# A change to a kernel

A Trainium2 kernel in raw Bass. Each change is traced through the code before it is run; then its result is given, and at the end why.

## The inputs

From the reference program:

~~~python
D_MODEL = 2048
BATCH = 1
SEQ = 256
DEPTH = 2
PLE_DIM = 256
N_BRANCH = 3
BRANCH_W = D_MODEL // 2
W_A = BRANCH_W
S5_GROUP = 16
S5_GROUPS = W_A // S5_GROUP
S5_STATE = 64
S5_DT_MIN = 0.001
S5_DT_MAX = 0.1
W_B = BRANCH_W
HY_ORDER = 2
HY_EMB = 33
HY_FF = 64
HY_DECAY_TARGET = 0.01
HY_FAST_DECAY = 0.3
HY_SLOW_DECAY = 1.5
MLA_HEADS = BRANCH_W // 128
MLA_NOPE = 128
MLA_ROPE = 64
MLA_V = 128
MLA_Q_LORA = D_MODEL // 4
MLA_KV_LORA = D_MODEL // 4
W_C = MLA_HEADS * MLA_V
ROPE_BASE = 10000.0
Q_BLOCK = 128
LN_EPS = 1e-5
RMS_EPS = 1e-6
DEEPNORM_ALPHA = (2 * DEPTH) ** 0.25
DEEPNORM_BETA = (8 * DEPTH) ** -0.25
SPLIT_SIZES = (W_A, W_A, 3 * W_B, W_B, MLA_Q_LORA, MLA_KV_LORA, MLA_ROPE, W_C,
               N_BRANCH * D_MODEL, D_MODEL)
N_IN = sum(SPLIT_SIZES)
kernel_name = "hybrid_s5_hyena_mla_deepnorm_encoder"
~~~

The reference program's inputs, by name, type and shape:

~~~text
x: float32 [1, 256, 2048]
p: float32 [2, 1, 256, 256]
positions: int32 [1, 256]
w_in: float32 [2, 2048, 16448]
s5_lambda_re: float32 [2, 2, 64, 64]
s5_lambda_im: float32 [2, 2, 64, 64]
s5_log_dt: float32 [2, 2, 64]
s5_b_re: float32 [2, 2, 64, 64, 16]
s5_b_im: float32 [2, 2, 64, 64, 16]
s5_c_re: float32 [2, 2, 64, 16, 64]
s5_c_im: float32 [2, 2, 64, 16, 64]
s5_d: float32 [2, 1024]
s5_w_glu: float32 [2, 1024, 1024]
s5_b_glu: float32 [2, 1024]
hy_conv_w: float32 [2, 3, 3072]
hy_conv_b: float32 [2, 3072]
hy_w1: float32 [2, 33, 64]
hy_b1: float32 [2, 64]
hy_w2: float32 [2, 64, 64]
hy_b2: float32 [2, 64]
hy_freq: float32 [2, 2, 64]
hy_w3: float32 [2, 64, 4096]
hy_b3: float32 [2, 4096]
hy_bias: float32 [2, 2, 1024]
mla_q_norm: float32 [2, 512]
mla_w_uq: float32 [2, 512, 1536]
mla_kv_norm: float32 [2, 512]
mla_w_ukv: float32 [2, 512, 2048]
w_lift: float32 [2, 3, 1024, 2048]
w_out: float32 [2, 2048, 2048]
w_ple: float32 [2, 256, 2048]
ln_g: float32 [2, 2048]
ln_b: float32 [2, 2048]
~~~

## The kernel

This version passes the check below. Parts that the changes do not touch are left out, as marked.

~~~python
import math
from contextlib import ExitStack
import numpy as np
import concourse.bass as bass
from concourse import mybir
F32 = mybir.dt.float32
F32R = mybir.dt.float32r
I32 = mybir.dt.int32
ALU = mybir.AluOpType
ACT = mybir.ActivationFunctionType
AX = mybir.AxisListType.X
P = 128
T = 256
D = 2048
# ... lines 15 to 17 left out
WT = W // P
# ... lines 19 to 21 left out
DIRS = 2
PAIRS = 4
COLS = WT * DIRS * PAIRS
CHUNKS = 4
CW = 512
STEP = 4
HOPS = T // STEP
SEG = HOPS + 2
# ... lines 30 to 67 left out
FILLS = {
# ... lines 69 to 73 left out
    "hyc":  [4, 4, 6, 4, 18, 18, 18, 18],
    "lift": [4, 4, 4, 4, 0, 0, 0, 0],
    "ple":  [5, 5, 8, 8, 2, 2, 2, 2],
# ... lines 77 to 83 stand in the diff
def nth(layer, stage, bank, n):
    before = sum(FILLS[s][bank] for s in STAGES[:STAGES.index(stage)])
    return layer * PER_LAYER[bank] + (before + 1) + n
def read_out(layer, stage, bank, n):
    return nth(layer, stage, bank, n) + 1
def columns(*parts):
    at, out = 0, {}
    for name, n in parts:
# ... lines 92 to 103 stand in the diff
    def did(self, ins):
        ins.then_inc(self.sem, 1)
        self.n += 1
    def wait(self, back=0):
        self.eng.wait_ge(self.sem, self.base + (self.n - back))
# ... lines 109 to 118 left out
def trunk(nc, x, blocks, lp, ln, bc, w1, w2, b3, decay, feats, pT, pos, angles, consts, out):
    with ExitStack() as ctx:
        def sb(name, cols, parts=P, dt=F32):
            return ctx.enter_context(nc.sbuf_tensor(name, [parts, cols], dt))
        def sem(name):
            return ctx.enter_context(nc.semaphore(name))
        XX = sb("XX", 2 * DT * T, dt=F32R)
        XH, XL = XX[:, 0:DT * T], XX[:, DT * T:2 * DT * T]
        ring = sb("ring", RING * HALF)
        WH, WL = sb("WH", BLK, dt=F32R), sb("WL", BLK, dt=F32R)
        CON = sb("CON", CP_N)
        PAR = sb("PAR", LP_N)
        LNP = sb("LNP", 2 * DT)
        ANG = sb("ANG", 2)
# ... lines 133 to 139 stand in the diff
        def area(at, n):
            return ARENA[:, at * T:(at + n) * T]
        def parts(name, at, n):
            return nc.alloc_sbuf_tensor_at(name, [P, n * T], F32R, offset=arena_at + at * T * 4)[:]
        def group(buf, i):
            return buf[:, i * 4 * T:(i + 1) * 4 * T]
        def split(ap, n):
            return ap.rearrange("p (n w) -> p n w", n=n)
        def con(name):
            return CON[:, CP[name][0]:CP[name][1]]
# ... lines 150 to 158 left out
        ident, ones, half_pi, token4 = con("ident"), con("ones"), ANG[:, 1:2], con("token4")
# ... lines 160 to 164 left out
        U4 = area(73, 8)
        T1, T2, V = area(65, 4), area(69, 4), area(81, 4)
        SP = area(85, 5)[:, 0:16 * SEG]
        TH, R4, RR = (area(85, 5)[:, 16 * SEG + i * COLS:16 * SEG + (i + 1) * COLS] for i in range(3))
        E, ET, F, M = area(90, 8), area(98, 4), area(102, 10), area(112, 2)
# ... lines 170 to 175 stand in the diff
        LRAW, GRAW = area(65, 3)[:, 0:640], area(68, 3)[:, 0:640]
        PA, PB = area(71, 1), area(72, 1)
        YAH, YAL, SIG = parts("YAH", 73, 8), parts("YAL", 81, 8), area(89, 8)
        SQ = area(121, 8)
        RS = area(113, 2)
        PR = area(71, 2)
# ... lines 182 to 208 left out
        def tiles(buf, at, n, w=T):
            return buf[:, at:at + n * w].rearrange("p (n w) -> p n w", w=w)
        bank = [ctx.enter_context(nc.psum_tensor(f"bank{b}", [P, CW], F32)) for b in range(8)]
        w_loaded = [sem(f"w_loaded{s}") for s in range(RING)]
        w_used = [sem(f"w_used{s}") for s in range(RING)]
        wh_ready = [sem(f"wh_ready{q}") for q in range(4)]
        parts_used = [sem(f"parts_used{q}") for q in range(4)]
        xh_ready, xl_ready = sem("xh_ready"), sem("xl_ready")
        yh_ready, yl_ready = sem("yh_ready"), sem("yl_ready")
        psum_full = [sem(f"psum_full{b}") for b in range(8)]
        psum_free = [sem(f"psum_free{b}") for b in range(8)]
        x_loaded = [sem(f"x_loaded{i}") for i in range(GROUPS)]
        consts_loaded, pos_loaded, params_loaded, bc_loaded = sem("consts_loaded"), sem("pos_loaded"), sem("params_loaded"), sem("bc_loaded")
        setup_step, zeroed, b3_free = sem("setup_step"), sem("zeroed"), sem("b3_free")
        late_loaded = sem("late_loaded")
        b3_loaded, b3_cleared = sem("b3_loaded"), sem("b3_cleared")
        dec_loaded, dec_free = sem("dec_loaded"), sem("dec_free")
        dve_step, act_step = sem("dve_step"), sem("act_step")
        rope_arg, rope_ready = sem("rope_arg"), sem("rope_ready")
# ... lines 228 to 234 stand in the diff
        gelu_ready, z_ready, glu_done = sem("gelu_ready"), sem("z_ready"), sem("glu_done")
        sq_ready, latent_ready, qk_ready = sem("sq_ready"), sem("latent_ready"), sem("qk_ready")
        max_ready, prob_ready = sem("max_ready"), sem("prob_ready")
        arg_ready, hid_ready = sem("arg_ready"), sem("hid_ready")
        taps_ready, abs_ready, ed_ready = sem("taps_ready"), sem("abs_ready"), sem("ed_ready")
        sums_ready = sem("sums_ready")
        z_in, yf_ready, yb_ready = sem("z_in"), sem("yf_ready"), sem("yb_ready")
        direct_ready = sem("direct_ready")
        mix_ready, mixh_ready, ples_ready = sem("mix_ready"), sem("mixh_ready"), sem("ples_ready")
        root_ready = sem("root_ready")
        var_ready, res_ready = sem("var_ready"), sem("res_ready")
        stored = sem("stored")
        u_scratch = nc.dram_tensor("u_scratch", (DEPTH, WT, P, T), F32).ap()
        y_scratch = nc.dram_tensor("y_scratch", (WT, P, T), F32).ap()
        block = ctx.enter_context(nc.Block())
        def load_number(layer, block_, turn=0, per=0):
# ... lines 251 to 253 left out
        def split_number(layer, block_, turn=0, per=0):
# ... lines 255 to 269 left out
        def make_wh(act, half, layer, *which):
            act.wait_ge(w_loaded[slot(which[0], half)], load_number(layer, *which) * 16)
            for q in (2 * half, 2 * half + 1):
                act.wait_ge(parts_used[q], split_number(layer, *which))
                nc.scalar.activation(wh[q], raw(which[0], q), ACT.Copy).then_inc(wh_ready[q], 1)
        def make_wl_quarter(q, layer, *which):
            nc.vector.wait_ge(wh_ready[q], split_number(layer, *which))
            nc.vector.tensor_tensor(wl[q], raw(which[0], q), wh[q].bitcast(F32),
                                    ALU.subtract).then_inc(w_used[slot(which[0], q // 2)], 1)
        def make_wl(eng, vec, layer, *which, halves=(0, 1)):
            for half in halves:
                for q in (2 * half, 2 * half + 1):
                    eng.wait_ge(wh_ready[q], split_number(layer, *which))
                    vec.tensor_tensor(wl[q], raw(which[0], q), wh[q].bitcast(F32),
                                      ALU.subtract).then_inc(w_used[slot(which[0], half)], 1)
        @block.sync
        def _(sp):
            flat = blocks.rearrange("l b h p n -> (l b h) p n")
            for s in (0, 1):
                sp.dma_start(slots[s], flat[s]).then_inc(w_loaded[s], 16)
            for i in range(GROUPS):
                sp.dma_start(group(RES, i), group(x, i)).then_inc(x_loaded[i], 16)
            for s in (2, 3):
                sp.dma_start(slots[s], flat[s]).then_inc(w_loaded[s], 16)
            with sp.Fori(1, DEPTH * HALVES // RING) as turn:
                for s in range(RING):
                    sp.wait_ge(w_used[s], turn * 2)
                    sp.dma_start(slots[s], flat[turn * RING + s]).then_inc(w_loaded[s], 16)
            for s in range(2):
                sp.wait_ge(w_used[s], DEPTH * HALVES // RING * 2)
                sp.dma_start(slots[s], flat[s]).then_inc(w_loaded[s], 16)
            for i in range(GROUPS):
                for b in (2 * i, 2 * i + 1):
                    sp.wait_ge(psum_free[b], read_out(DEPTH - 1, "out", b, 1))
# ... lines 304 to 306 left out
        def _(pool):
# ... lines 308 to 310 left out
            pool.dma_start(PAR[:], lp[0]).then_inc(params_loaded, 16)
            pool.wait_ge(x_loaded[GROUPS - 1], 16)
            pool.dma_start(CON[:], consts).then_inc(consts_loaded, 16)
            pool.sem_inc(y4_free, 1)
            with pool.Fori(0, DEPTH) as layer:
# ... lines 316 to 318 left out
                pool.dma_start(area(49, 16), bc[layer]).then_inc(bc_loaded, 16)
                for m in range(WT):
                    pool.wait_ge(psum_free[m % 2], read_out(layer, "ax", m % 2, m // 2))
# ... lines 322 to 324 left out
                    by_step = u_scratch[layer, m].rearrange("(q g) (t c) -> t g q c", q=PAIRS, t=STEP)
                    for t in range(STEP):
                        pool.dma_start(split(U4[32 * t:32 * t + 32, m * T:(m + 1) * T], PAIRS), by_step[t]).then_inc(u4_loaded, 16)
                with pool.Fori(0, WT) as ct:
                    pool.wait_ge(psum_free[7], read_out(layer, "s5", 7, ct))
# ... lines 330 to 338 stand in the diff
                pool.dma_start(FE[0:33, :], feats).then_inc(late_loaded, 16)
                for c in range(CHUNKS):
                    if c:
                        pool.wait_ge(psum_free[7], read_out(layer, "hyc", 7, hyc((c - 1) // 2, "taps", (c - 1) % 2, 7)))
# ... lines 343 to 347 left out
                    if c == 0:
                        pool.wait_ge(psum_full[5], nth(layer, "mla", 5, 8))
                    elif c == 2:
                        pool.wait_ge(psum_free[7], read_out(layer, "hyc", 7, hyc(0, "inv", 1, 7)))
# ... lines 352 to 355 left out
                pool.dma_start(PAR[:], lp[layer + 1]).then_inc(params_loaded, 16)
                pool.dma_start(PTI, pT[layer]).then_inc(late_loaded, 16)
                pool.wait_ge(late_loaded, layer * 64 + 64)
        def round_phase(dve, st, src, k, r, last=None):
            v = nc.vector
            st.did(v.tensor_scalar(k, src, INV_2PI, MAGIC, ALU.mult, ALU.add)); st.wait()
            st.did(v.tensor_scalar(k, k, -MAGIC, None, ALU.add)); st.wait()
            st.did(v.scalar_tensor_tensor(out=r, in0=k, scalar=-PI_1, in1=src, op0=ALU.mult, op1=ALU.add)); st.wait()
# ... lines 364 to 371 left out
        def _(dve):
            v = nc.vector
            S = [SP0[:, i * COLS:(i + 1) * COLS] for i in range(12)]
            lre, lim, ldt = (PAR[:, LP[name][0]:LP[name][1]] for name in ("lam_re", "lam_im", "log_dt"))
            def step_sizes(sa):
                k, r, e, dt = S[0], S[1], S[2], S[3]
                sa.did(v.tensor_scalar(k, ldt, 1 / math.log(2), MAGIC, ALU.mult, ALU.add)); sa.wait()
                sa.did(v.tensor_scalar(k, k, -MAGIC, None, ALU.add)); sa.wait()
                sa.did(v.scalar_tensor_tensor(out=r, in0=k, scalar=-LN2_1, in1=ldt, op0=ALU.mult, op1=ALU.add)); sa.wait()
# ... lines 381 to 394 left out
            def step_angles(sa):
                dt, a, th = S[3], S[5], S[6]
                sa.did(v.tensor_tensor(a, lre, dt, ALU.mult)); sa.wait()
                sa.did(v.tensor_tensor(S[7], lim, dt, ALU.mult)); sa.wait()
# ... lines 399 to 413 left out
            for i in range(GROUPS):
                dve.wait_ge(xh_ready, i + 1)
                v.tensor_tensor(group(XL, i), group(RES, i), group(XH, i).bitcast(F32), ALU.subtract).then_inc(xl_ready, 1)
# ... lines 417 to 421 left out
            with dve.Fori(0, DEPTH) as layer:
                st = Steps(dve, dve_step, layer, DVE_STEPS)
                full = lambda b, s, n: dve.wait_ge(psum_full[b], nth(layer, s, b, n))
                out_of = lambda b, s, n: dve.wait_ge(psum_free[b], read_out(layer, s, b, n))
                free = lambda ins, b: ins.then_inc(psum_free[b], 1)
# ... lines 427 to 453 left out
                st.did(v.tensor_tensor(S[4], lre, lre, ALU.mult)); st.wait()
                st.did(v.tensor_tensor(S[5], lim, lim, ALU.mult)); st.wait()
# ... lines 456 to 460 left out
                st.did(v.tensor_tensor(S[6], S[2], lim, ALU.mult)); st.wait()
# ... lines 462 to 464 left out
                st.did(v.tensor_tensor(S[7], S[0], lim, ALU.mult)); st.wait()
                st.did(v.tensor_tensor(S[6], S[6], S[7], ALU.subtract)); st.wait()
# ... lines 467 to 478 left out
                st.did(v.tensor_tensor(lr[2], PA[:, 0:COLS], PB[:, 0:COLS], ALU.subtract)); st.wait()
# ... lines 480 to 483 left out
                def product(a, b, o, n, minus, plus):
# ... lines 485 to 488 left out
                    st.did(v.tensor_tensor(o_r, pa, pb, ALU.subtract)); st.wait()
# ... lines 490 to 501 left out
                for r in range(2):
                    for d in range(2):
                        for raw_, tab, n in ((LRAW, LE, 4), (GRAW, GT, 5)):
                            src = raw_[:, r * 5 * COLS:(r * 5 + n) * COLS].rearrange("p (k c d q) -> p d c q k", k=n, d=2, q=PAIRS)[:, d]
                            dst = tab.rearrange("p (c r d q k) -> p r d c q k", r=2, d=2, q=PAIRS, k=n)[:, r, d]
                            if (d == 0) == (n == 4):
                                src = src[:, :, :, ::-1]
# ... lines 509 to 522 left out
                with dve.Fori(0, WT) as ct:
                    st.enter(ct, DVE_S5_STEPS)
                    def add_block(j):
                        tile_ = PROJ[:, bass.ds(ct * (8 * T) + j * T, T)]
                        dve.wait_ge(moved, layer * (9 * WT) + (ct * WT + (j + WT + 1)))
                        free(v.tensor_tensor(tile_, tile_, bank[j % 2][:, 0:T], ALU.add), j % 2)
# ... lines 529 to 544 left out
                    wl_for(0, 1)
                    st.did(v.tensor_tensor(terms(half(T2, 1), 4), bi, l_r, ALU.mult))
                    wl_for(0, 2)
# ... lines 548 to 553 stand in the diff
                    st.wait()
                    for g in range(2):
                        v.tensor_tensor(own(E, 1, g), flat(half(T2, 0), g), flat(half(T2, 1), g), ALU.add).then_inc(e_ready, 1)
                    wl_for(0, 3)
                    turns = TH[:, bass.ds(ct * 8, 8)].unsqueeze(2).to_broadcast([P, 8, HOPS])
                    hops = token4.unsqueeze(1).to_broadcast([P, 8, HOPS])
                    dve.wait_ge(e_ready, layer * (4 * WT) + (ct * 4 + 4))
# ... lines 561 to 565 left out
                    add_block(0)
                    st.wait()
                    v.tensor_tensor(half(CS, 1), half(T2, 1), half(T2, 0), ALU.subtract).then_inc(frac_ready, 1)
                    st.did(v.tensor_tensor(terms(T1, 5), cr, g_r, ALU.mult))
                    dve.wait_ge(frac_ready, layer * WT + (ct + 1))
                    wl_for(1, 2)
# ... lines 572 to 580 stand in the diff
                    st.did(v.tensor_tensor(terms(T1, 5), cr, g_i, ALU.mult))
                    wl_for(2, 2)
                    add_block(1)
                    st.did(v.tensor_tensor(terms(T2, 5), ci, g_r, ALU.mult))
# ... lines 585 to 591 stand in the diff
                    add_block(2)
                    wl_for(3, 3)
                    cos_, sin_ = half(CS, 0), half(CS, 1)
                    dve.wait_ge(phase_ready, layer * WT + (ct + 1))
                    dve.wait_ge(f_ready, layer * (2 * WT) + (ct * 2 + 2))
                    full(2, "s5", ct)
                    st.did(v.tensor_tensor(half(T1, 0), cos_, bank[2][:, :], ALU.mult))
                    wl_for(4, 0)
                    free(v.tensor_tensor(half(T1, 1), sin_, bank[2][:, :], ALU.mult), 2)
                    wl_for(4, 1)
                    add_block(3)
                    full(3, "s5", ct)
                    st.did(v.tensor_tensor(half(T2, 0), cos_, bank[3][:, :], ALU.mult))
                    wl_for(4, 2)
# ... lines 606 to 612 stand in the diff
                    out_of(2, "s5", ct)
                    st.did(v.tensor_tensor(half(V, 1), half(T2, 0), half(T1, 1), ALU.subtract))
                    wl_for(5, 1)
                    add_block(4)
                    two = lambda b: b.rearrange("p (r c) -> p r c", r=2)
                    st.wait()
                    for d in range(2):
                        way = slice(None) if d == 0 else slice(None, None, -1)
                        seg = slice(d * T, (d + 1) * T)
# ... lines 622 to 634 stand in the diff
                    v.tensor_tensor(state(0), by_seg(half(V, 0)), by_seg(half(T2, 1)), ALU.subtract).then_inc(s_ready, 1)
                    wl_for(6, 2)
                    v.tensor_tensor(state(1), by_seg(half(T2, 0)), by_seg(half(V, 1)), ALU.add).then_inc(s_ready, 1)
                    wl_for(6, 3)
# ... lines 639 to 654 stand in the diff
                    free(v.tensor_scalar(rs, bank[4 + i][:, 0:T], 1 / 512, 1e-6, ALU.mult, ALU.add), 4 + i)
                    out_of(4 + i, "mla", 0)
# ... lines 657 to 670 left out
                def rotate(x1, x2, n, o1, o2, t1, t2):
# ... lines 672 to 674 left out
                    st.did(v.tensor_tensor(o1, t1, t2, ALU.subtract)); st.wait()
# ... lines 676 to 686 left out
                v.tensor_tensor(YAL, U, YAH.bitcast(F32), ALU.subtract).then_inc(yl_ready, 1)
# ... lines 688 to 767 left out
                def even_odd(o, c):
# ... lines 769 to 774 left out
                    v.tensor_tensor(ED[:, 2 * CW:4 * CW], b, f, ALU.subtract).then_inc(ed_ready, 1)
                def sums(o, c):
                    dve.wait_ge(abs_ready, layer * CHUNKS + (o * 2 + c + 1))
                    st.did(v.tensor_tensor(HH[:, 0:2 * CW], HH[:, 0:2 * CW], HH[:, 2 * CW:4 * CW], ALU.add)); st.wait()
                    v.tensor_tensor(SUM[:, c * CW:(c + 1) * CW], HH[:, 0:CW], HH[:, CW:2 * CW], ALU.add).then_inc(sums_ready, 1)
# ... lines 780 to 943 left out
                def low_part(i):
                    dve.wait_ge(xh_ready, layer * GROUPS + (GROUPS + i + 1))
                    v.tensor_tensor(group(XL, i), group(RES, i), group(XH, i).bitcast(F32), ALU.subtract).then_inc(xl_ready, 1)
# ... lines 947 to 980 left out
        def _(act):
# ... lines 982 to 988 left out
            for i in range(GROUPS):
                act.wait_ge(x_loaded[i], 16)
                a.activation(group(XH, i), group(RES, i), ACT.Copy).then_inc(xh_ready, 1)
            with act.Fori(0, DEPTH) as layer:
                st = Steps(act, act_step, layer, ACT_STEPS)
                full = lambda b, s, n: act.wait_ge(psum_full[b], nth(layer, s, b, n))
                out_of = lambda b, s, n: act.wait_ge(psum_free[b], read_out(layer, s, b, n))
                free = lambda ins, b: ins.then_inc(psum_free[b], 1)
# ... lines 997 to 1003 left out
                for m in range(WT):
# ... lines 1005 to 1009 left out
                    a.activation(by_step, bank[m % 2][:, T:2 * T].rearrange("p (c t) -> p t c", t=STEP), ACT.Copy).then_inc(moved, 1)
                    if m == 1:
                        act.wait_ge(consts_loaded, 16)
                    if 1 <= m < 5:
                        clear = (E[:, 0:4 * T], E[:, 4 * T:8 * T], F[:, 0:5 * T], F[:, 5 * T:10 * T])[m - 1]
                        a.activation(clear, CON[:, 0:clear.shape[1]], ACT.Copy, scale=0.0).then_inc(zeroed, 1)
                act.wait_ge(tanh_ready, layer * 3 + 3)
                with act.Fori(0, WT) as ct:
                    st.enter(ct, ACT_S5_STEPS)
                    def evict(j):
                        full(j % 2, "s5", ct * 4 + j // 2)
                        a.activation(PROJ[:, bass.ds(ct * (8 * T) + j * T, T)], bank[j % 2][:, T:2 * T], ACT.Copy).then_inc(moved, 1)
                    def turned(q):
                        b = 4 + q % 2
                        full(b, "s5", ct * (3, 2)[q % 2] + q // 2)
                        free(a.activation(ET[:, q % 2 * CW:(q % 2 + 1) * CW], bank[b][:, :], ACT.Copy), b)
# ... lines 1026 to 1032 stand in the diff
                    split_high(0)
                    evict(0)
# ... lines 1035 to 1040 stand in the diff
                    act.wait_ge(frac_ready, layer * WT + (ct + 1))
                    cos_, sin_ = CS[:, 0:CW], CS[:, CW:2 * CW]
                    st.did(a.activation(cos_, sin_, ACT.Abs))
# ... lines 1044 to 1050 left out
                    a.activation(rts[:, PAIRS:8, 0:HOPS - 1], rate(PAIRS), ACT.Copy).then_inc(phase_ready, 1)
# ... lines 1052 to 1061 left out
                    for q in range(PAIRS):
                        for t in range(STEP):
                            ins = window(q, t)
                        if q < 2:
                            make_wh(act, q, layer, B_S5 + 7, ct, 8)
                    free(ins, 4)
# ... lines 1068 to 1080 stand in the diff
                    out_of(4 + i, "mla", 0)
                    a.activation(ROOTS[2 * i], RS[:, i * T:(i + 1) * T], ACT.Sqrt).then_inc(root_ready, 1)
                def silu(i):
# ... lines 1084 to 1097 left out
                a.activation(YAH, U, ACT.Copy).then_inc(yh_ready, 1)
# ... lines 1099 to 1107 left out
                for h in range(HEADS):
# ... lines 1109 to 1115 left out
                    for b in range(2):
# ... lines 1117 to 1122 left out
                        for t in range(2):
                            full(t, "lifta", h // 2)
                            act.wait_ge(psum_free[2 + t], nth(layer, "lifta", 2 + t, h // 2))
# ... lines 1126 to 1130 left out
                def yb_high(half):
                    part = slice(half * 4 * T, (half + 1) * 4 * T)
                    act.wait_ge(yb_ready, layer * 2 + (half + 1))
                    a.activation(YBH[:, part], BC[:, part], ACT.Copy).then_inc(yh_ready, 1)
                for k in range(24):
                    o, s_ = k // 12, k % 12
                    make_wh(act, 0, layer, B_LIFT + 24 + k + 1)
                    if k == 0:
                        out_of(7, "mla", 7)
                        full(3, "lifta", 3)
                        a.activation(YCH, YC, ACT.Copy).then_inc(yh_ready, 1)
# ... lines 1142 to 1156 left out
                    if k % 6 == 3:
                        g = k // 6
                        for t in range(2):
# ... lines 1160 to 1162 left out
                            else:
                                act.wait_ge(psum_free[2 + t], nth(layer, "hyc", 2 + t, g))
                            free(a.activation(GA[:, t, :], bank[t][:, :], ACT.Sigmoid), t)
                    if s_ == 9:
                        full(7, "hyc", hyc(o, "fwd", 1, 7))
                        act.wait_ge(z_in, layer * ZIN + (26 if o else 24))
                        for m in range(8):
                            a.activation(HH[:, m * T:(m + 1) * T], BC[:, m * T:(m + 1) * T], ACT.Copy, scale=par("hy_bias", o * 8 + m)).then_inc(direct_ready, 1)
# ... lines 1171 to 1183 left out
                for m in range(10):
# ... lines 1185 to 1188 left out
                    if m in mix_pairs:
                        for n in mix_pairs[m]:
                            full(4 + n % 4, "ple", n // 4)
                            a.activation(MIXH[:, n * CW:(n + 1) * CW], bank[4 + n % 4][:, :], ACT.Copy).then_inc(mixh_ready, 1)
# ... lines 1193 to 1208 left out
                for g in range(GROUPS):
# ... lines 1210 to 1217 left out
                    a.activation(group(XH, g), group(RES, g), ACT.Copy).then_inc(xh_ready, 1)
                st.end()
        @block.tensor
        def _(pe):
            mm = nc.tensor.matmul
            for b in range(8):
                pe.sem_inc(psum_free[b], 1)
            for q in range(4):
                pe.sem_inc(parts_used[q], 1)
            with pe.Fori(0, DEPTH) as layer:
                def take_bank(b, stage, n):
                    pe.wait_ge(psum_free[b], nth(layer, stage, b, n))
                def out_of(b, stage, n):
                    pe.wait_ge(psum_free[b], read_out(layer, stage, b, n))
                def done(ins, b):
                    ins.then_inc(psum_full[b], 1)
                pending = []
                def release(ins):
                    if pending:
                        ins.then_inc(*pending.pop(0))
# ... lines 1238 to 1319 left out
                def wide_block(b, *which):
                    wide_half(b, 0, *which)
                    done(wide_half(b, 1, *which), b)
                for m in range(WT):
                    take_bank(m % 2, "ax", m // 2)
                    wide_block(m % 2, B_AX + m)
                settle()
# ... lines 1327 to 1333 stand in the diff
                    def turn(q):
                        b = 4 + q % 2
                        if q == 0:
                            pe.wait_ge(e_ready, layer * (4 * WT) + (ct * 4 + 4))
                        take_bank(b, "s5", ct * (3, 2)[q % 2] + q // 2)
                        for i in range(4):
                            ins = nc.tensor.transpose(bank[b][:, i * P:(i + 1) * P], part_of(E, i % 2, i // 2, q, P), ident)
                            if i < 3:
                                release(ins)
# ... lines 1343 to 1360 stand in the diff
                        for d in range(2):
                            at, first = (1 - d) * 96, (STEP - 1) * (1 - d) * 32
# ... lines 1363 to 1385 stand in the diff
                    block_at(0)
                    block_at(1)
# ... lines 1388 to 1411 left out
                for k in range(WT):
                    w = unsplit(B_GLU + k // 2)
                    pe.wait_ge(gelu_ready, layer * WT + (k + 1))
                    for m in range(WT):
                        if k == 0 and m % 2 == 0:
                            take_bank(m // 2, "glu", 0)
                        at = (k % 2 * WT + m) * P
# ... lines 1419 to 1493 left out
                def taps(o, c):
# ... lines 1495 to 1499 left out
                    for q in (0, 2, 1, 3):
                        d, t = q // 2, q % 2
                        rows = slice(64 * d, 64 * d + 64)
# ... lines 1503 to 1584 left out
                for m in range(10):
                    take_bank(m % 2, "ple", m // 2)
                    whole_block(m % 2, xh, xl, B_PLE + m)
                    if m in (1, 4):
                        pe.wait_ge(mix_ready, layer * 16 + 16)
                        for n in range(4 * (m // 4), 4 * (m // 4) + 4):
                            b = 4 + n % 4
                            take_bank(b, "ple", n // 4)
                            for i in range(4):
                                at = i % 2 * D + (2 * n + i // 2) * P
# ... lines 1595 to 1645 left out
                for g in range(GROUPS):
                    for b in (2 * g, 2 * g + 1):
                        take_bank(b, "out", 1)
                    for m in range(4 * g, 4 * g + 4):
                        b = 2 * g + m // 2 % 2
                        for t in range(2):
                            at = (m % 2 * 2 + t) * P
# ... lines 1653 to 1656 left out
    return np.concatenate(tiles_, axis=1)
# ... lines 1658 to 1698 left out
def feature_tiles(a):
    return np.ascontiguousarray(np.moveaxis(a.reshape(-1, P), 1, 0))
def shape_constants():
    con = np.zeros((P, CP_N), np.float32)
    def put(name, a):
        con[:, CP[name][0]:CP[name][1]] = a
# ... lines 1705 to 1707 left out
    order = np.concatenate([np.arange(P), 255 - np.arange(P)])
    by_parity = np.concatenate([np.arange(0, T, 2), np.arange(1, T, 2)])
    put("cos", fold(np.cos(ang)[:, order]))
    put("sin", fold(np.sin(ang)[:, order]))
    put("icos", np.cos(ang.T)[:P, by_parity] / T)
    put("isin", -np.sin(ang.T)[:P, by_parity] / T)
# ... lines 1714 to 1719 stand in the diff
    n_ch = 2 * W
    tl = np.linspace(0.0, 1.0, T, dtype=np.float32)[:, None]
# ... lines 1722 to 1728 left out
def kernel(x, p, positions, w_in, s5_lambda_re, s5_lambda_im, s5_log_dt, s5_b_re, s5_b_im, s5_c_re, s5_c_im,
# ... lines 1730 to 1732 left out
    from concourse.bass_utils import run_bass_kernel_spmd
    def tile_rows(a):
# ... lines 1735 to 1742 stand in the diff
        conv_b=hy_conv_b, w1=hy_w1, b1=hy_b1, w2=hy_w2, b2=hy_b2, freq=hy_freq, w3=hy_w3, b3=hy_b3, bias=hy_bias,
        q_norm=mla_q_norm, w_uq=mla_w_uq, kv_norm=mla_kv_norm, w_ukv=mla_w_ukv, w_lift=w_lift, w_out=w_out,
        w_ple=w_ple, ln_g=ln_g, ln_b=ln_b).items()}
    i = arrays
    con, angles, feats, decay = shape_constants()
    blocks, lp, ln, bc, b3 = [], [], [], [], []
    for l in range(DEPTH):
        blocks.append(weight_blocks(i["w_in"][l], i["w_glu"][l], i["w_uq"][l], i["w_ukv"][l], i["w3"][l],
                                    i["w_lift"][l], i["w_ple"][l], i["w_out"][l]))
# ... lines 1752 to 1758 stand in the diff
        ln.append(np.concatenate([feature_tiles(i[k][l]) for k in ("ln_g", "ln_b")], axis=1))
        b = np.stack([i["b_re"][l], i["b_im"][l]]).reshape(2, DIRS, WT, PAIRS, 2, STATE, 16)
        c = np.stack([i["c_re"][l], i["c_im"][l]]).reshape(2, DIRS, WT, PAIRS, 2, 16, STATE)
        both = np.stack([b.transpose(4, 5, 2, 0, 1, 3, 6), c.transpose(4, 6, 2, 0, 1, 3, 5)], axis=3)
        bc.append(both.reshape(P, -1))
        b3.append(i["b3"][l].reshape(2, CHUNKS, CW).transpose(1, 0, 2))
# ... lines 1765 to 1783 left out
~~~

## The check

Each version is built for the chip and then run in the instruction-level simulator with its race detector on. The run must end, and the outputs must be finite and agree with the reference within bounds. A version can fail by a data race, a semaphore race, a deadlock, NaN or inf, wrong values, a read of memory that it has not written, or a refusal by the build. The simulator fills memory that was never written with NaN and refuses most reads of bytes that still belong to an earlier tile.

## Change 1, to the kernel above

~~~diff
--- before.py
+++ after.py
@@ -77,7 +77,7 @@
     "out":  [2, 2, 2, 2, 2, 2, 2, 2],
 }
 ZIN = 24 + 2
-DVE_STEPS, DVE_S5_STEPS = 437, 23
+DVE_STEPS, DVE_S5_STEPS = 429, 22
 SETUP_STEPS = 31
 ACT_STEPS, ACT_S5_STEPS = 8, 1
 PER_LAYER = [sum(FILLS[s][b] for s in STAGES) for b in range(8)]
@@ -92,12 +92,12 @@
         out[name] = (at, at + n)
         at += n
     return out, at
-LP, LP_N = columns(("lam_re", COLS), ("lam_im", COLS), ("log_dt", COLS), ("d4", WT * PAIRS), ("b_glu", WT),
+LP, LP_N = columns(("lam_re", COLS), ("lam_im", COLS), ("log_dt", COLS), ("d", WT), ("b_glu", WT),
                    ("conv_w0", 24), ("conv_w1", 24), ("conv_w2", 24), ("conv_b", 24), ("hy_bias", 16),
                    ("q_norm", 4), ("kv_norm", 4),
                    ("b1", 1), ("b2", 1), ("freq0", 1), ("freq1", 1))
 CP, CP_N = columns(("cos", 2 * T), ("sin", 2 * T), ("icos", T), ("isin", T), ("token4", HOPS),
-                   ("ident", P), ("ones", P))
+                   ("ident", P), ("ones", P), ("eye4", 32))
 class Steps:
     def __init__(self, eng, sem, layer, per_layer, first=0):
         self.eng, self.sem, self.base, self.n, self.per = eng, sem, layer * per_layer + first, 0, per_layer
@@ -133,7 +133,7 @@
         ROPE = sb("ROPE", 2 * T)
         NS = sb("NS", 16)[:]
         SM = sb("SM", 8)
-        sb("pad", 24)
+        sb("pad", 16)
         arena_at = nc.sbuf_base
         assert arena_at % 128 == 0, arena_at
         ARENA = nc.alloc_sbuf_tensor_at("ARENA", [P, 130 * T + T // 2], F32, offset=arena_at)
@@ -170,6 +170,7 @@
         CS, RT = area(116, 4), area(120, 2)
         LE, GT = area(122, 2), area(124, 3)[:, 0:COLS * 10]
         BK = ARENA[:, 126 * T + T // 2:130 * T + T // 2]
+        UC, DIAG = area(127, 1), area(128, 1)[:, 0:32]
         Y4 = area(0, 1)
         UP = [(ET if m < 4 else BK)[:, m % 4 * T:(m % 4 + 1) * T] for m in range(WT)]
         SP0 = area(25, 3)
@@ -228,7 +229,8 @@
         half_angles, tanh_ready = sem("half_angles"), sem("tanh_ready")
         us_written, us_landed, u4_loaded = sem("us_written"), sem("us_landed"), sem("u4_loaded")
         moved = sem("moved")
-        e_ready = sem("e_ready")
+        e_ready, diag_ready = sem("e_ready"), sem("diag_ready")
+        uc_ready = sem("uc_ready")
         frac_ready, phase_ready = sem("frac_ready"), sem("phase_ready")
         f_ready, m_ready, s_ready = sem("f_ready"), sem("m_ready"), sem("s_ready")
         ys_written, y4_free, y_loaded = sem("ys_written"), sem("y4_free"), sem("y_loaded")
@@ -330,9 +332,11 @@
                     pool.dma_start(y_scratch[ct], Y4).then_inc(ys_written, 16)
                     pool.wait_ge(ys_written, layer * (16 * WT) + (ct * 16 + 16))
                     pool.sem_inc(y4_free, 1)
-                    by_pair = y_scratch[ct].rearrange("(t g) (q c) -> q g t c", t=STEP, q=PAIRS)
+                    by_group = y_scratch[ct].rearrange("(g t h) (q c) -> q g h t c", g=2, t=STEP, q=PAIRS)
                     for q in range(PAIRS):
-                        pool.dma_start(split(U4[32 * q:32 * q + 32, bass.ds(ct * T, T)], STEP), by_pair[q]).then_inc(y_loaded, 16)
+                        for g_ in range(2):
+                            rows = slice(32 * q + 16 * g_, 32 * q + 16 * g_ + 16)
+                            pool.dma_start(split(U4[rows, bass.ds(ct * T, T)], STEP), by_group[q, g_]).then_inc(y_loaded, 16)
                 pool.wait_ge(yl_ready, layer * 4 + 1)
                 pool.dma_start(W1[0:33, :], w1[layer]).then_inc(late_loaded, 16)
                 pool.dma_start(W2[0:64, :], w2[layer]).then_inc(late_loaded, 16)
@@ -548,6 +552,8 @@
                     rows = [slice(64 * g, 64 * g + 64) for g in range(2)]
                     own = lambda buf, r, g: buf.rearrange("p (r n g h) -> p r n g h", r=2, g=2, h=16)[rows[g], r, :, g, :]
                     flat = lambda buf, g: buf[rows[g], :].rearrange("p (n h) -> p n h", h=16)
+                    dve.wait_ge(psum_free[4], nth(layer, "s5", 4, ct * 3))
+                    v.tensor_tensor(DIAG, con("eye4"), PAR[:, bass.ds(ct + LP["d"][0], 1)].to_broadcast([P, 32]), ALU.mult).then_inc(diag_ready, 1)
                     st.wait(2)
                     for g in range(2):
                         v.tensor_tensor(own(E, 0, g), flat(half(T1, 0), g), flat(half(T1, 1), g), ALU.subtract).then_inc(e_ready, 1)
@@ -572,9 +578,12 @@
                     st.did(v.tensor_tensor(terms(T2, 5), ci, g_i, ALU.mult))
                     wl_for(1, 3)
                     ft = [b[:, 0:40 * 16] for b in (T1, T2)]
+                    own_f = lambda r, g: F.rearrange("p (r n g c) -> p r n g c", r=2, g=2, c=80)[rows[g], r, :, g, :]
+                    flat_f = lambda buf, g: buf[rows[g], :].rearrange("p (n c) -> p n c", c=80)
+                    dve.wait_ge(psum_free[7], nth(layer, "s5", 7, ct))
                     for g in range(2):
                         st.wait(g)
-                        st.did(v.tensor_tensor(own(F, 0, g), flat(ft[0], g), flat(ft[1], g), ALU.subtract))
+                        st.did(v.tensor_tensor(own_f(0, g), flat_f(ft[0], g), flat_f(ft[1], g), ALU.subtract))
                         if g:
                             st.wait()
                         wl_for(2, g)
@@ -585,7 +594,7 @@
                     wl_for(2, 3)
                     st.wait()
                     for g in range(2):
-                        v.scalar_tensor_tensor(out=own(F, 1, g), in0=flat(ft[0], g), scalar=-1.0, in1=flat(ft[1], g),
+                        v.scalar_tensor_tensor(out=own_f(1, g), in0=flat_f(ft[0], g), scalar=-1.0, in1=flat_f(ft[1], g),
                                                op0=ALU.mult, op1=ALU.subtract).then_inc(f_ready, 1)
                         wl_for(3, g)
                     wl_for(3, 2)
@@ -606,7 +615,6 @@
                     free(v.tensor_tensor(half(T2, 1), sin_, bank[3][:, :], ALU.mult), 3)
                     wl_for(4, 3)
                     out_of(3, "s5", ct)
-                    dve.wait_ge(psum_free[7], nth(layer, "s5", 7, ct))
                     st.wait()
                     st.did(v.tensor_tensor(half(V, 0), half(T1, 0), half(T2, 1), ALU.add))
                     wl_for(5, 0)
@@ -622,13 +630,13 @@
                         for r in range(2):
                             st.did(v.tensor_tensor_scan(two(T1)[:, r, seg][:, way], RT[:, seg][:, way], two(V)[:, r, seg][:, way], 0.0, ALU.mult, ALU.add))
                         wl_for(5, 2 + d)
+                    add_block(5)
                     cosb, sinb = (b.unsqueeze(1).to_broadcast([P, 2, CW]) for b in (cos_, sin_))
                     st.wait()
                     st.did(v.tensor_tensor(two(V), cosb, two(T1), ALU.mult))
                     wl_for(6, 0)
                     st.did(v.tensor_tensor(two(T2), sinb, two(T1), ALU.mult))
                     wl_for(6, 1)
-                    add_block(5)
                     st.wait()
                     state = lambda r: segs[:, r * 8:(r + 1) * 8, 1:HOPS + 1]
                     by_seg = lambda b: b.rearrange("p (n c) -> p n c", n=8)
@@ -639,16 +647,12 @@
                     dve.wait_ge(s_ready, layer * (2 * WT) + (ct * 2 + 2))
                     wl_for(7, 0)
                     add_block(6)
-                    st.did(v.tensor_tensor(split(V[:, 0:T], PAIRS), split(U4[:, bass.ds(ct * T, T)], PAIRS),
-                                           PAR[:, bass.ds(ct * PAIRS + LP["d4"][0], PAIRS)].unsqueeze(2).to_broadcast([P, PAIRS, HOPS]), ALU.mult))
                     for q in range(1, 4):
                         wl_for(7, q)
-                    dve.wait_ge(y4_free, layer * WT + (ct + 1))
                     add_block(7)
                     st.wait()
-                    full(7, "s5", ct)
-                    free(v.tensor_tensor(Y4, V[:, 0:T], bank[7][:, 0:T], ALU.add), 7)
                     st.leave(WT)
+                out_of(7, "s5", WT - 1)
                 for i in range(2):
                     rs = RS[:, i * T:(i + 1) * T]
                     full(4 + i, "mla", 0)
@@ -1026,7 +1030,8 @@
                     def window(q, t):
                         rows = slice(32 * t, 32 * t + 32)
                         src = bank[4][32 * q:32 * q + 32, (3 - t) * 32:(7 - t) * 32]
-                        return a.activation(M[rows, q * P:(q + 1) * P], src, ACT.Copy)
+                        by_group = lambda b, order: b.rearrange(order, t=STEP, g=2)
+                        return a.activation(by_group(M[rows, q * P:(q + 1) * P], "p (g t h) -> p t g h"), by_group(src, "p (t g h) -> p t g h"), ACT.Copy)
                     def split_high(j):
                         for half in range(2):
                             make_wh(act, half, layer, B_S5 + j + 1, ct, 8)
@@ -1035,6 +1040,8 @@
                     split_high(1)
                     evict(1)
                     act.wait_ge(us_landed, layer * WT + WT)
+                    act.wait_ge(u4_loaded, layer * (64 * WT) + (ct * 64 + 64))
+                    a.activation(UC, U4[:, bass.ds(ct * T, T)], ACT.Copy).then_inc(uc_ready, 1)
                     turned(0)
                     turned(1)
                     make_wh(act, 0, layer, B_S5 + 3, ct, 8)
@@ -1068,13 +1075,16 @@
                     evict(6)
                     split_high(7)
                     evict(7)
+                    act.wait_ge(y4_free, layer * WT + (ct + 1))
+                    full(7, "s5", ct)
+                    free(a.activation(Y4, bank[7][:, 0:T], ACT.Copy), 7)
                     st.leave(WT)
                 for b in (0, 1):
                     out_of(b, "s5", 31)
                 a.activation(SQ, PROJ[:, 24 * T:32 * T], ACT.Square).then_inc(sq_ready, 1)
                 act.wait_ge(s_ready, layer * (2 * WT) + 2 * WT)
                 for ct in range(WT):
-                    act.wait_ge(y_loaded, layer * (64 * WT) + 64 * (ct + 1))
+                    act.wait_ge(y_loaded, layer * (128 * WT) + 128 * (ct + 1))
                     a.activation(Ut[:, ct, :].rearrange("p (c t) -> p c t", t=STEP),
                                  U4[:, ct * T:(ct + 1) * T].rearrange("p (t c) -> p c t", t=STEP), ACT.Gelu_apprx_tanh).then_inc(gelu_ready, 1)
                 for i in range(2):
@@ -1327,7 +1337,7 @@
                 pe.wait_ge(consts_loaded, 16)
                 with pe.Fori(0, WT) as ct:
                     part_of = lambda buf, r, d, q, w: buf[:, (r * 8 + d * PAIRS + q) * w:(r * 8 + d * PAIRS + q + 1) * w]
-                    u4 = lambda q: U4[:, bass.ds(ct * T + q * HOPS, HOPS)]
+                    uc = lambda q: UC[:, q * HOPS:(q + 1) * HOPS]
                     def block_at(j):
                         take_bank(j % 2, "s5", ct * 4 + j // 2)
                         wide_block(j % 2, B_S5 + j, ct, 8)
@@ -1343,18 +1353,20 @@
                         done(ins, b)
                     def inputs(q):
                         if q == 0:
-                            pe.wait_ge(u4_loaded, layer * (64 * WT) + (ct * 64 + 64))
+                            pe.wait_ge(uc_ready, layer * WT + (ct + 1))
                             take_bank(2, "s5", ct)
                             take_bank(3, "s5", ct)
                         out_of(4 + q % 2, "s5", ct * (3, 2)[q % 2] + q // 2)
                         for i in range(4):
                             d, r = i // 2, i % 2
-                            o = bank[2 + r][:, (d * PAIRS + q) * HOPS:(d * PAIRS + q + 1) * HOPS]
-                            ins = mm(o, ET[:, q % 2 * CW + i * P:q % 2 * CW + (i + 1) * P], u4(q), start=True, stop=True)
-                            if q == PAIRS - 1 and d == 1:
-                                done(ins, 2 + r)
-                            else:
-                                release(ins)
+                            for g in range(2):
+                                o = bank[2 + r][64 * g:64 * g + 64, (d * PAIRS + q) * HOPS:(d * PAIRS + q + 1) * HOPS]
+                                at = q % 2 * CW + i * P + 64 * g
+                                ins = mm(o, ET[:, at:at + 64], uc(q), start=True, stop=True)
+                                if q == PAIRS - 1 and d == g == 1:
+                                    done(ins, 2 + r)
+                                else:
+                                    release(ins)
                     def lags():
                         pe.wait_ge(f_ready, layer * (2 * WT) + (ct * 2 + 2))
                         take_bank(4, "s5", ct * 3 + 2)
@@ -1363,23 +1375,26 @@
                             for r in range(2):
                                 for q in range(PAIRS):
                                     w_ = part_of(E, r, d, q, P)[:, first:first + 32]
-                                    f = part_of(F, r, d, q, 160)[:, d * 32:d * 32 + P]
-                                    ins = mm(bank[4][32 * q:32 * q + 32, at:at + P], w_, f, start=(d == r == 0), stop=(d == r == 1), skip_group_check=True)
-                                    if not d == r == 1 or q < PAIRS - 1:
-                                        release(ins)
+                                    f = part_of(F, r, d, q, 160).rearrange("p (g k h) -> p k g h", g=2, h=16)[:, d:d + STEP]
+                                    release(mm(bank[4][32 * q:32 * q + 32, at:at + P], w_, f, start=(d == r == 0), stop=False, skip_group_check=True))
+                        pe.wait_ge(diag_ready, layer * WT + (ct + 1))
+                        for q in range(PAIRS):
+                            ins = mm(bank[4][32 * q:32 * q + 32, 96:P], ident[:, 32 * q:32 * q + 32], DIAG, start=False, stop=True, skip_group_check=True)
                         done(ins, 4)
                     def outputs():
                         pe.wait_ge(s_ready, layer * (2 * WT) + (ct * 2 + 2))
                         out_of(4, "s5", ct * 3 + 2)
                         take_bank(7, "s5", ct)
                         for q in range(PAIRS):
-                            o = bank[7][:, q * HOPS:(q + 1) * HOPS]
-                            release(mm(o, M[:, q * P:(q + 1) * P], u4(q), start=True, stop=False))
+                            o = [bank[7][64 * g:64 * g + 64, q * HOPS:(q + 1) * HOPS] for g in range(2)]
+                            for g in range(2):
+                                release(mm(o[g], M[:, q * P + 64 * g:q * P + 64 * g + 64], uc(q), start=True, stop=False))
                             for d in range(2):
                                 for r in range(2):
-                                    f = part_of(F, r, d, q, 160)[:, (1 - d) * 32:(1 - d) * 32 + P]
+                                    f = lambda g: part_of(F, r, d, q, 160)[:, g * 80 + (1 - d) * 16:g * 80 + (1 - d) * 16 + 64]
                                     x_ = part_of(SP, r, d, q, SEG)[:, 2 * d:2 * d + HOPS]
-                                    ins = mm(o, f, x_, start=False, stop=(d == 1 and r == 1))
+                                    for g in range(2):
+                                        ins = mm(o[g], f(g), x_, start=False, stop=(d == 1 and r == 1))
                         done(ins, 7)
                     for b in (0, 1):
                         out_of(b, "ax", 3)
@@ -1714,6 +1729,7 @@
     put("token4", STEP * np.arange(HOPS))
     put("ident", np.eye(P))
     put("ones", 1.0)
+    put("eye4", np.tile(np.eye(32), (PAIRS, 1)))
     half = 32
     inv = np.float32(10000.0) ** (-np.arange(half, dtype=np.float32) / np.float32(half))
     angles = np.stack([np.tile(inv, 4), np.full(P, HALF_PI, np.float32)], axis=1).astype(np.float32)
@@ -1735,8 +1751,6 @@
         return np.ascontiguousarray(np.moveaxis(a.reshape(T, -1, P), (2, 1), (0, 1)).reshape(P, -1))
     def states(a):
         return a.reshape(DIRS, WT, PAIRS, 2, STATE).transpose(3, 4, 1, 0, 2).reshape(P, COLS)
-    def pair_rows(a):
-        return np.tile(a.reshape(WT * PAIRS, 2 * 16).T, (STEP, 1))
     arrays = {k: np.asarray(v) for k, v in dict(
         x=x, p=p, positions=positions, w_in=w_in, lre=s5_lambda_re, lim=s5_lambda_im, ldt=s5_log_dt, b_re=s5_b_re,
         b_im=s5_b_im, c_re=s5_c_re, c_im=s5_c_im, d=s5_d, w_glu=s5_w_glu, b_glu=s5_b_glu, conv_w=hy_conv_w,
@@ -1752,7 +1766,7 @@
         twice = lambda a: np.tile(a, 2)[:, None]
         ldt = np.broadcast_to(i["ldt"][l][:, :, None], (DIRS, W // 16, STATE))
         lp.append(np.concatenate(
-            [states(i["lre"][l]), states(i["lim"][l]), states(ldt), pair_rows(i["d"][l]), feature_tiles(i["b_glu"][l])]
+            [states(i["lre"][l]), states(i["lim"][l]), states(ldt), feature_tiles(i["d"][l]), feature_tiles(i["b_glu"][l])]
             + [feature_tiles(i["conv_w"][l, k]) for k in range(3)]
             + [feature_tiles(i[k][l]) for k in ("conv_b", "bias", "q_norm", "kv_norm")]
             + [twice(i["b1"][l]), twice(i["b2"][l]), twice(i["freq"][l, 0]), twice(i["freq"][l, 1])], axis=1))
~~~

### Trace

1. Hunks in order.
- Constants: DVE_STEPS 437 to 429, DVE_S5_STEPS 23 to 22.
- LP: "d4" (32 columns) becomes "d" (8). CP gains "eye4" (32). pad goes from 24 to 16.
- New views `UC` and `DIAG` at areas 127 and 128; new semaphores diag_ready, uc_ready.
- Pool: eight y loads per ct instead of four, with new row order (g t h).
- DVE: DIAG write behind a psum_free[4] wait; F layout becomes (r n g c), behind an earlier psum_free[7] wait; add_block(5) moves; the U4 product and Y4 add go; `out_of(7, "s5", WT - 1)` follows the loop.
- ACT: M written in (g t h) order, UC copy, Y4 copy with y4_free, y_loaded by 128.
- PE: 64-column halves in inputs and outputs, a strided F operand and DIAG matmuls in lags.
- Host: eye4, and d through feature_tiles.

2. Counts and space. One `st.did` goes per ct: 23-1=22, and 8 trips give 437-429=8. SBUF: CON +32, PAR -24, pad -8, net 0, so arena_at is unchanged.

3. y loads. 8 DMAs × 16 = 128 per ct; the wait is `layer * (128 * WT) + 128 * (ct + 1)`: 128 at ct=0, 512 at ct=3, 1024 at ct=7. Rows 32q+16g to +16 receive [16, 4, 64] in order h, t, c. This matches the source order "q g h t c".

4. F layout. Width is 2·8·2·80=2560=10T. ft is 640=8·80. `part_of(F, r, d, q, 160)` holds two 80-column groups, each five taps of 16. Outputs slice g*80+(1-d)*16, 64 wide: for d=1, g=1 that is 80..144; for d=0, g=1 it is 96..160, inside the part. Lags take k=d..d+3 as (k, g, h), 128 columns, which is the old order. Off-diagonal columns stay zero, since the clears cover all ten areas and each group's rows write only their own columns.

5. M and PSUM groups. M's columns become (g t h), so out rows 64g..64g+63 carry t, h of group g, agreeing with F's 64-column slice. Halves g=0 and g=1 in bank 7 lie in different quadrants. The Trainium skill's PSUM page says a first_mm clears only the written quadrants of the bank, so the interleaved groups do not clear each other. Each q's group finishes before the next q starts. A 64-wide output at partitions 0 or 64 is a legal column position.

6. DIAG product. Stationary `ident[:, 32 * q:32 * q + 32]` selects rows 32q.. of DIAG, giving d on the diagonal. Columns 96:128 are lag 0: row block t of M takes columns (3-t)*32 onward, so output time t lands at 96. start=False adds onto bits set by d=0 (96:224). The done on the last q=3 matmul follows all of them. Correct values.

7. F and E across trips. F's rewrite at ct waits psum_free[7] at nth(ct), which is the read-out of fill ct-1, incremented by ACT after `full(7, "s5", ct)`. E's rewrite is covered by psum_free[4] at ct*3, the read-out of lags fill (ct-1)*3+2. At ct=7 that is 21, after fill 20. Does it deadlock? ACT's Y4 copy needs y4_free ct+1, which Pool gives after storing ct-1, itself after ACT's earlier release. No cycle.

8. After the loop: RS is area 113..115, M is 112..114. `out_of(7, "s5", WT - 1)` orders RS after M's last use, as the wait before the Y4 add did. SQ (121..129) overwrites UC and DIAG on ACT after its own full(7) of ct=7, so PE has finished with them.

9. eye4 before its load? DVE writes E, cleared by ACT after consts_loaded, just below. The printed lines between DIAG and E hold only `st.wait(2)`, so the wait on the clears has to stand earlier.

10. UC: who else owns those bytes? BK is 126.5T..130.5T, and UP puts m=4..7 there: UP[4]=126.5T..127.5T, UP[5]=127.5T..128.5T. UC at 127T..128T overlaps UP[4] and UP[5]. ACT copies into UC below `act.wait_ge(us_landed, layer * WT + WT)` and the u4_loaded wait, so the stores of UP come first; at ct≥1 ACT has passed full(7) of ct-1. This closes.

11. DIAG is columns 128T..128T+32, inside UP[5]. Is its write ordered after Pool's store of UP[5] to u_scratch? The only new guard is `dve.wait_ge(psum_free[4], nth(layer, "s5", 4, ct * 3))`. At ct=0 that counts earlier fills of bank 4; the ax phase takes `m % 2`, banks 0 and 1. In layer 0 the value can be reached from `pe.sem_inc(psum_free[b], 1)` and says nothing of Pool's store.

12. Does another path bring us_landed to DVE? Before DIAG come wl_for(0, ...) steps, which wait wh_ready from ACT's `split_high(0)`. ACT's us_landed wait stands after `split_high(1)` and `evict(1)`, later on ACT. PE's uc_ready wait is in inputs, whose results DVE takes at full(2), far later. add_block(0) is also after DIAG. psum_free[0] and [1] precede Pool's store, since Pool waits for them to start it. bc_loaded comes from a DMA issued before the m loop. DVE's older writes at this point (T1, T2, E) lie outside ET and BK, so they needed no such wait. Lines 427 to 453, 509 to 522 and 529 to 544 are left out, and a wait there could close it; no printed line does.

13. Weighing. Layout, counts, PSUM groups and semaphore thresholds agree. UC is the guarded twin; DIAG shares the same overlaid bytes on another engine without the us_landed wait. At ct=0 a DVE write and a DMA read of UP[5] have no printed order between them. Forecast: a data race on those 32 columns, with a pass possible should a left-out DVE wait cover the stores.

Verdict before the run: it fails with a data race (chance of passing: 45 in 100).

### Result

The version failed with a data race.

~~~text
RaceCondition: Single-core race (core 0)
WRITE(ARENA_49) without proper synchronization with prior op READ(ARENA_49) that updates us_written to 96, but this WRITE only waited on us_written >= 0. The prior op is SDMA packets on SWDGE queue 0 (qPoolDynamic) engines 0,1,2,3,4,5,6,7,8,9,10,11,12,13,14,15 (#31 on engine 0).
Prior Instruction I-301 :  PL DMACopy out=[dt.float32@u_scratch_set:R[Pool_tmp_299][[256, 128], [1, 256]], R64[Pool_bcreg1_lo:Pool_bcreg1_hi]] in=[dt.float32@ARENA_49_set+32640:[[33408, 128], [1, 256]], R64[Pool_bcreg1_lo:Pool_bcreg1_hi]] queue=qPoolDynamic mode=Copy oob_is_err=True cce_op=AluOpType.bypass single_packet=False ant_dge_precooked=False  update:S[us_written]+=16
Current Instruction I-1045 : DVE TensorTensor out=[dt.float32@ARENA_49_set+32768:[[33408, 128], [1, 32]]] in=[dt.float32@CON_set+1856:[[1888, 128], [1, 32]], dt.float32@PAR_set:R[DVE_tmp_1050][[332, 128], [0, 32]]] op=AluOpType.mult  update:S[diag_ready]++1
~~~

## Trying a fix

Steps 11 to 13 found it: I-1045 writes `DIAG` at element 32768, or 128T, inside `UP[5]`, while I-301's store from 32640, or 127.5T, may be reading. DVE needs ACT's `us_landed` threshold ahead of that write; `UC` is already guarded.

~~~diff
--- before.py
+++ after.py
@@ -553,4 +553,5 @@
                     own = lambda buf, r, g: buf.rearrange("p (r n g h) -> p r n g h", r=2, g=2, h=16)[rows[g], r, :, g, :]
                     flat = lambda buf, g: buf[rows[g], :].rearrange("p (n h) -> p n h", h=16)
+                    dve.wait_ge(us_landed, layer * WT + WT)
                     dve.wait_ge(psum_free[4], nth(layer, "s5", 4, ct * 3))
                     v.tensor_tensor(DIAG, con("eye4"), PAR[:, bass.ds(ct + LP["d"][0], 1)].to_broadcast([P, 32]), ALU.mult).then_inc(diag_ready, 1)
~~~

DVE now writes `DIAG` only after all eight stores of the layer, as ACT does for `ET` and `UC`. The printed Pool wait in the loop of those stores asks only for the ax read-outs, so a deadlock is unlikely. No step count or space total changes. The remaining risk is a fault that the race hid: the `eye4` read before its load, a `Y4` or `F` order on another engine, or a left-out user of areas 127 and 128. Chance of passing: 83 in 100.

The patched version passed the check.

The pass confirms that `dve.wait_ge(us_landed, layer * WT + WT)` cures the fault in the check; it was not run on a chip. That this threshold stands for eight finished stores rests on left-out lines. `UP[5]` needs six, so at ct=0 `DIAG` may wait for two more. The overlap and the whole change stay. The threshold holds no ct, so the wait could also stand once per layer, before the DVE loop.

## Why change 1 failed

The rule comes from the message and from the Trainium skill's DMA page: a DMA's completion semaphore is what tells that it is done. Before the change no DVE write in the ct loop whose view is printed fell inside `BK`, so those writes needed no wait on these stores; the place of `PROJ` is left out. A chip could send d products in place of u to u_scratch if the copy were late; how often is not run.

The trace in hindsight. The forecast was right. Steps 11 and 12 decided it, and 127.5·256 = 32640, 128·256 = 32768 and 6·16 = 96 agree with the message.

The other counts hold: 22 and 429 steps, a net space change of 0, 128 per ct, 640 = 8·80, and fill 20.

Steps 12 and 13 left room for a wait in left-out lines. The result settles them: none ordered this write. The patched version passes with `UC` still at area 127, which supports step 10 in the simulator. Step 9's doubt about eye4 is not named by the message, and the patched version passes with that read in place, though its added wait comes before the read too.

To carry over. To carry over, when a change gives a new buffer bytes that another view already overlays: list every earlier access to those bytes by a DMA or another engine, and off TensorE the writing engine's own too, and find on the writing engine, before the write, a wait that follows from the completion of each, directly or through other semaphores (for its own accesses an explicit drain serves too); a guarded sibling on another engine does not cover it.
